# A change to a kernel

A Trainium2 kernel in Tile for eight cores. Each change is traced through the code before it is run; then its result is given, and at the end why.

## The inputs

From the reference program:

~~~python
D_MODEL = 1024
BATCH = 1
SEQ = 1024
DEPTH = 1
HEAD_DIM = 64
SWA_Q_HEADS = 8
SWA_KV_HEADS = 2
SWA_GROUP = SWA_Q_HEADS // SWA_KV_HEADS
WINDOW = 128
BLOCK = 128
FOX_HEADS = 8
SWA_WIDTH = SWA_Q_HEADS * HEAD_DIM
SWA_KV_WIDTH = SWA_KV_HEADS * HEAD_DIM
FOX_WIDTH = FOX_HEADS * HEAD_DIM
NUM_BUCKETS = 32
MAX_DISTANCE = 128
PEER_HEADS = 8
N_KEYS = 128
N_EXPERTS = N_KEYS * N_KEYS
PEER_TOPK = 16
PEER_QDIM = 128
PEER_HALF = PEER_QDIM // 2
PEER_CHUNK = 128
N_MOD = 6
EPS = 1e-6
NEG = -1e30
IN_SPLITS = (SWA_WIDTH, SWA_KV_WIDTH, SWA_KV_WIDTH, FOX_WIDTH, FOX_WIDTH, FOX_WIDTH, FOX_HEADS, D_MODEL, D_MODEL)
IN_WIDTH = sum(IN_SPLITS)
IN_OFFSETS = tuple(int(o) for o in np.cumsum(IN_SPLITS)[:-1])
kernel_name = "gated_swa_fox_peer_hybrid"
_drawn_inputs = setup_float32
def setup_float32(seed: int = 0) -> dict:
    key = jax.random.key(0)
    ks = jax.random.split(key, 20)
    f32 = jnp.float32
    nrm = lambda k, shape, s: jax.random.normal(k, shape, f32) * s
    return {
        "x": nrm(ks[0], (BATCH, SEQ, D_MODEL), 1.0),
        "c": nrm(ks[1], (BATCH, D_MODEL), 1.0),
        "norm_mix_g": 1.0 + nrm(ks[2], (DEPTH, D_MODEL), 0.02),
        "norm_ffn_g": 1.0 + nrm(ks[3], (DEPTH, D_MODEL), 0.02),
        "w_ada": nrm(ks[4], (DEPTH, D_MODEL, N_MOD * D_MODEL), 0.5 * D_MODEL ** -0.5),
        "b_ada": nrm(ks[5], (DEPTH, N_MOD * D_MODEL), 0.02),
        "w_in": nrm(ks[6], (DEPTH, D_MODEL, IN_WIDTH), D_MODEL ** -0.5),
        "b_forget": 2.0 + nrm(ks[7], (DEPTH, FOX_HEADS), 0.5),
        "sinks": nrm(ks[8], (DEPTH, SWA_Q_HEADS), 0.5),
        "w_branch_a": nrm(ks[9], (DEPTH, SWA_WIDTH, D_MODEL), SWA_WIDTH ** -0.5),
        "w_branch_b": nrm(ks[10], (DEPTH, FOX_WIDTH, D_MODEL), FOX_WIDTH ** -0.5),
        "w_out": nrm(ks[11], (DEPTH, D_MODEL, D_MODEL), D_MODEL ** -0.5),
        "rel_bias": nrm(ks[12], (NUM_BUCKETS, SWA_Q_HEADS), 0.5),
        "w_query": nrm(ks[13], (DEPTH, D_MODEL, PEER_HEADS * PEER_QDIM), D_MODEL ** -0.5),
        "sub_keys": nrm(ks[14], (DEPTH, PEER_HEADS, 2, N_KEYS, PEER_HALF), PEER_HALF ** -0.5),
        "expert_down": nrm(ks[15], (DEPTH, N_EXPERTS, D_MODEL), D_MODEL ** -0.5),
        "expert_up": nrm(ks[16], (DEPTH, N_EXPERTS, D_MODEL), 0.3),
        "final_norm_g": 1.0 + nrm(ks[17], (D_MODEL,), 0.02),
    }
def setup_float32(seed=0):
    import zlib
    import numpy as np
    out = dict(_drawn_inputs(seed))
    spreads = {}
    factors = {'norm_mix_g': 8.0,
     'norm_ffn_g': 7.541,
     'b_ada': 4.055,
     'b_forget': 2.716,
     'sinks': 104.297,
     'rel_bias': 3.675,
     'final_norm_g': 22.616}
    for name, (base, spread) in spreads.items():
        noise = np.random.default_rng([zlib.crc32(name.encode()), seed]).standard_normal(out[name].shape)
        drawn = base * np.exp(spread * noise) if base else spread * noise
        out[name] = __import__('jax').numpy.asarray(drawn.astype(out[name].dtype))
    for name, factor in factors.items():
        out[name] = (out[name] * factor).astype(out[name].dtype)
    return out
def setup_inputs():
    return {k: jnp.asarray(v).astype(jnp.bfloat16) for k, v in setup_float32(0).items()}
~~~

## The kernel

This version passes the check below. Parts that the changes do not touch are left out, as marked.

~~~python
from contextlib import ExitStack
import numpy as np
import concourse.bass as bass
from concourse import mybir
from concourse.kernels.custom_comms import mesh
F32 = mybir.dt.float32
BF = mybir.dt.bfloat16
HF = mybir.dt.float16
I32 = mybir.dt.int32
ALU = mybir.AluOpType
ACTF = mybir.ActivationFunctionType
AX = mybir.AxisListType
RG = [list(range(8))]
CORES = ("core_a", "core_b", "hbm")
NEG = -1e30
def input_shard_spec():
    return {
        "w_ada": (None, None, CORES),
        "b_ada": (None, CORES),
        "b_forget": (None, CORES),
        "sinks": (None, CORES),
        "rel_bias": (None, CORES),
        "expert_down": (None, CORES, None),
        "expert_up": (None, CORES, None),
    }
def _bucket_table():
    d = np.clip(255 - np.arange(384), 0, 127)
    large = 16 + (np.log(np.maximum(d, 1) / 16) / np.log(128 / 16) * 16).astype(np.int32)
    large = np.minimum(large, 31)
    b = np.where(d < 16, d, large)
    dist = 255 - np.arange(384)
    valid = (dist >= 0) & (dist < 128)
    onehot = (np.arange(32)[:, None] == b[None, :]) & valid[None, :]
    mask = np.where(valid, 0.0, NEG)
    rev = (382 - np.arange(384)) % 384
    onehot = np.stack([onehot, onehot[:, rev]], axis=1)
    mask = np.stack([mask, mask[rev]])
    return np.concatenate([onehot.astype(np.float32), mask[None].astype(np.float32)])
CAND = [(a, b) for a in range(16) for b in range(16) if (a + 1) * (b + 1) <= 16]
def _cand_groups():
    groups, off = [], 0
    for a0, na, nb in ((0, 1, 16), (1, 1, 8), (2, 1, 5), (3, 1, 4), (4, 1, 3), (5, 3, 2), (8, 8, 1)):
        groups.append((a0, na, nb, off))
        off += na * nb
    return groups, off
def kernel(tc, ins, outs):
    nc = tc.nc
    out = outs[0]
    PE, DVE, ACT, POOL, SP = nc.tensor, nc.vector, nc.scalar, nc.gpsimd, nc.sync
    PSUM = bass.MemoryType.PSUM
    pid = nc.sync.partition_id()
    import ml_dtypes
    bf16 = ml_dtypes.bfloat16
    groups, ncand = _cand_groups()
    codes = np.zeros(64, np.int32)
    for a0, na, nb, off in groups:
        for i in range(na):
            for b in range(nb):
                codes[off + i * nb + b] = (a0 + i) * 16 + b
    c_irep = nc.inline_tensor(np.repeat(np.arange(128), 8).astype(np.float16)[None, :], name="c_irep")
    eye = np.eye(128)
    c_id = nc.inline_tensor(
        np.concatenate([eye.astype(np.float16).view(np.int16), eye.astype(bf16).view(np.int16)], axis=1), name="c_id"
    )
    tri_ = (np.arange(128)[:, None] <= np.arange(128)[None, :]).astype(np.float32)
    pq_ = (np.arange(128)[:, None] // 8 == np.arange(128)[None, :] // 8).astype(np.float32)
    cz = np.where(tri_.T > 0, 0.0, NEG)
    rows = lambda v: np.broadcast_to(v[None, :], (128, v.size))
    c_w = nc.inline_tensor(
        np.concatenate(
            [
# ... lines 72 to 76 left out
                rows(np.arange(16).astype(np.float16).view(np.int32)),
                np.stack([cz, cz.T], axis=1).astype(bf16).reshape(128, 256).view(np.int32),
            ],
            axis=1,
        ),
        name="c_w",
    )
    selt = np.zeros((33, 8, 128))
    for tb in range(8):
        selt[[tb, 8 + tb, 16 + tb], tb, :] = 1.0
    c_r = nc.inline_tensor(
        np.concatenate([_bucket_table().reshape(33, 768), selt.reshape(33, 1024)], axis=1).astype(bf16), name="c_r"
    )
    scr = nc.dram_tensor("bias_scr", [2, 128, 384], BF)
    es = ExitStack()
    P0 = es.enter_context(tc.tile_pool(name="p0", bufs=1))
    PS = es.enter_context(tc.tile_pool(name="ps", bufs=1, space=PSUM))
    def psa(shape, dt, name):
        return PS.tile(shape, dt, name=name, tag="a", bufs=2)
    def psb(shape, dt, name):
        return PS.tile(shape, dt, name=name, tag="b", bufs=3)
    def psf(shape, dt, name):
        return PS.tile(shape, dt, name=name, tag="f", bufs=1)
    FA = es.enter_context(ExitStack())
    fa = FA.enter_context(tc.tile_pool(name="fa", bufs=1))
    X1 = FA.enter_context(ExitStack())
    x1 = X1.enter_context(tc.tile_pool(name="x1", bufs=1))
    MS = es.enter_context(ExitStack())
    ET = mybir.EngineType
    MS.enter_context(tc.manual_schedule(engines={ET.PE, ET.Activation, ET.SP, ET.DVE}))
    crow = x1.tile([8, 128], BF, name="crow")
    SP.dma_start(crow[:], ins["c"][0].rearrange("(k p) -> k p", p=128))
    xown = fa.tile([128, 1024], BF, name="xown")
    SP.dma_start(xown[:], ins["x"][0, bass.ds(pid * 128, 128), :])
    cid = P0.tile([128, 256], mybir.dt.int16, name="cid")
    SP.dma_start(cid[:], c_id[:])
    identh, identb = cid[:, 0:128].bitcast(HF), cid[:, 128:256].bitcast(BF)
    wada = x1.tile([128, 8, 768], BF, name="wada")
    for n in range(2):
        SP.dma_start(wada[:, n * 4 : n * 4 + 4], ins["w_ada"][0, n * 512 : (n + 1) * 512, :].rearrange("(k p) n -> p k n", p=128))
    bada = x1.tile([6, 128], BF, name="bada")
    SP.dma_start(bada[:], ins["b_ada"][0].rearrange("(j p) -> j p", p=128))
    win = ins["w_in"][0].rearrange("(k p) n -> p k n", p=128)
    wa = fa.tile([128, 8, 641], BF, name="wa")
    kvh = pid // 4
    wsrc = (768 + pid * 64, pid * 64, 1280 + pid * 64, 512 + kvh * 64, 1792 + pid * 64, 640 + kvh * 64)
    for n in (4, 5):
        SP.dma_start(wa[:, :, n * 64 : (n + 1) * 64], win[:, :, bass.ds(wsrc[n], 64)])
    SP.dma_start(wa[:, :, 384:385], win[:, :, bass.ds(2304 + pid, 1)])
    for n in (0, 1):
        SP.dma_start(wa[:, :, n * 64 : (n + 1) * 64], win[:, :, bass.ds(wsrc[n], 64)])
    cr = fa.tile([33, 1792], BF, name="cr")
    SP.dma_start(cr[:], c_r[:])
    cw = P0.tile([128, 712], I32, name="cw")
    ident, tri, pq = [cw[:, n * 128 : (n + 1) * 128].bitcast(F32) for n in range(3)]
# ... lines 132 to 136 left out
    gv = x1.tile([24, 128], BF, name="gv")
# ... lines 138 to 140 left out
    relb = x1.tile([33, 128], BF, name="relb")
    POOL.memset(relb[:], 1.0)
    rel = x1.tile([32, 1], BF, name="rel")
    POOL.dma_start(rel[:], ins["rel_bias"][:, :])
    bfo = fa.tile([128, 1], BF, name="bfo")
    POOL.dma_start(bfo[:], ins["b_forget"][0].partition_broadcast(128))
    snk = fa.tile([128, 1], BF, name="snk")
    POOL.dma_start(snk[:], ins["sinks"][0].partition_broadcast(128))
    onesf = P0.tile([128, 128], F32, name="onesf")
    DVE.memset(onesf[:], 1.0)
    onesb = P0.tile([128, 128], HF, name="onesb")
    DVE.memset(onesb[:], 1.0)
    mhalf = P0.tile([128, 2], F32, name="mhalf")
    POOL.memset(mhalf[:, 0:1], -0.5)
    POOL.memset(mhalf[:, 1:2], 1e-6)
    mcol = fa.tile([128, 16, 66], HF, name="mcol")
    DVE.memset(mcol[:], 0.0)
    vsb = fa.tile([128, 8, 2, 65], HF, name="vsb")
    DVE.memset(vsb[:], 1.0)
    qF, kF, qS, kS = [fa.tile([66, 1024], HF, name=n) for n in ("qF", "kF", "qS", "kS")]
    DVE.memset(kF[64:66, :], 64.0)
    DVE.memset(kS[64:66, :], 64.0)
    wab = fa.tile([128, 8, 1024], BF, name="wab", tag="wab", bufs=1)
    wout = fa.tile([128, 8, 1024], BF, name="wout")
    cf = x1.tile([8, 128], F32, name="cf")
# ... lines 166 to 168 left out
    chl = x1.tile([8, 2, 128], HF, name="chl")
# ... lines 170 to 174 left out
    cT = x1.tile([128, 8, 2], HF, name="cT")
    DVE.tensor_copy(cT[:].rearrange("p k c -> p c k"), pc[:])
    ssq = x1.tile([128, 2], F32, name="ssq")
    junk = x1.tile([128, 1024], BF, name="junk")
    ACT.activation(junk[:], xown[:], ACTF.Square, accum_out=ssq[:, 0:1])
    DVE.tensor_scalar(ssq[:, 1:2], ssq[:, 0:1], 1.0 / 1024, 1e-6, ALU.mult, ALU.add)
    rr = x1.tile([128, 1], F32, name="rr")
    POOL.tensor_tensor(rr[:], ssq[:, 1:2], mhalf[:, 0:1], ALU.pow)
    xn = x1.tile([128, 1024], HF, name="xn")
# ... lines 184 to 187 left out
    xnT = x1.tile([128, 8, 128], HF, name="xnT")
# ... lines 189 to 195 left out
    msum = x1.tile([128, 6], F32, name="msum")
    DVE.tensor_reduce(msum[:], pm[:], AX.X, ALU.add)
    DVE.tensor_tensor(msum[:], msum[:], pmb[:], ALU.add)
    modT = P0.tile([128, 48], F32, name="modT")
# ... lines 200 to 202 left out
    hT = P0.tile([128, 8, 8, 128], HF, name="hT", tag="hT", bufs=1)
# ... lines 204 to 219 left out
    gT = P0.tile([128, 24], F32, name="gT")
    DVE.tensor_copy(gT[:], pg[:])
    brow = fa.tile([128, 2, 384], BF, name="brow")
    bias = fa.tile([128, 2, 256], BF, name="bias")
    ACT.preload_act_table_set("natural_log_exp_and_others")
    A1 = P0.tile([128, 8], F32, name="A1")
    DVE.scalar_tensor_tensor(A1[:], modT[:, 8:16], 1.0, gT[:, 0:8], ALU.add, ALU.mult)
    sh1, sh2, gt2 = modT[:, 0:8], modT[:, 24:32], modT[:, 40:48]
    ws = fa.tile([128, 8, 641], HF, name="ws")
    def scale_w(c0, c1, on_act):
        for k in range(8):
            if k in on_act:
                ACT.activation(ws[:, k, c0:c1], wa[:, k, c0:c1], ACTF.Copy, scale=A1[:, k : k + 1])
            else:
                DVE.tensor_scalar(ws[:, k, c0:c1], wa[:, k, c0:c1], A1[:, k : k + 1], None, ALU.mult)
    scale_w(256, 385, (1, 4, 7))
    sh1h = fa.tile([128, 8], HF, name="sh1h")
    DVE.tensor_copy(sh1h[:], sh1)
    shb = x1.tile([128, 8, 128], HF, name="shb")
    DVE.tensor_copy(shb[:], sh1h[:].unsqueeze(2).to_broadcast([128, 8, 128]))
    pvb = psb([128, 129], F32, "pvb")
    for k in range(8):
        PE.matmul(pvb[:], shb[:, k, :], wa[:, k, 256:385], start=k == 0, stop=k == 7)
    ACT.copy(relb[0:32, :], rel[:].to_broadcast([32, 128]))
    for n in range(2):
        pb_ = psb([128, 384], F32, "pb_")
        PE.matmul(pb_[:], relb[:], oh[:, n, :], start=True, stop=True)
        ACT.copy(brow[:, n, :], pb_[:])
    for n in range(2):
        SP.dma_start(scr[n], brow[:, n, :])
    for n in range(2):
        SP.dma_start(wa[:, :, 385 + n * 128 : 513 + n * 128], win[:, :, bass.ds(2312 + n * 1024 + pid * 128, 128)])
    for n in range(2):
        SP.dma_start(bias[:, n, :], scr[n].flatten()[127 : 127 + 383 * 128].rearrange("(q j) -> q j", j=383)[:, 0:256])
    SP.dma_start(wab[0:64, :, :], ins["w_branch_b"][0].rearrange("(h p) n -> p h n", p=64))
    SP.dma_start(wab[64:128, :, :], ins["w_branch_a"][0].rearrange("(h p) n -> p h n", p=64))
    SP.dma_start(wout[:], ins["w_out"][0].rearrange("(k p) n -> p k n", p=128))
    scale_w(0, 128, (1, 4, 7))
    vb = fa.tile([128, 129], F32, name="vb")
    DVE.tensor_copy(vb[:], pvb[:])
    nbf = fa.tile([128, 1], F32, name="nbf")
    DVE.scalar_tensor_tensor(nbf[:], vb[:, 128:129], -1.0, bfo[:], ALU.mult, ALU.subtract)
    A2 = P0.tile([128, 8], F32, name="A2")
    DVE.scalar_tensor_tensor(A2[:], modT[:, 32:40], 1.0, gT[:, 8:16], ALU.add, ALU.mult)
    gt1 = P0.tile([128, 8], F32, name="gt1")
    DVE.tensor_scalar(gt1[:], modT[:, 16:24], 0.5, None, ALU.mult)
    X1.close()
    x2p = FA.enter_context(tc.tile_pool(name="x2p", bufs=1))
    sks = x2p.tile([128, 8, 2, 64], BF, name="sks")
    SP.dma_start(sks[:], ins["sub_keys"][0].rearrange("h c k d -> k h c d"))
    WdT = P0.tile([128, 8, 2048], BF, name="WdT")
    wds = []
    for i in range(16):
        wd = P0.tile([128, 1024], BF, name="wd", tag="wd", bufs=4)
        SP.dma_start(wd[:], ins["expert_down"][0, i * 128 : (i + 1) * 128, :])
        wds.append(wd)
    nwd = [0]
    wd_open = []
    def wd_pe(n):
        for i in range(nwd[0], min(16, nwd[0] + n)):
            pwd = (psb if i % 2 else psf)([128, 8, 128], BF, "pwd")
            for d in range(8):
                PE.transpose(pwd[:, d, :], wds[i][:, d * 128 : (d + 1) * 128], identb)
            wd_open.append((i, pwd))
            nwd[0] = i + 1
    def wd_out(engines):
        for i, pwd in wd_open:
            e = engines[i % len(engines)]
            (e.copy if e is ACT else e.tensor_copy)(WdT[:, :, i * 128 : (i + 1) * 128], pwd[:])
        wd_open.clear()
    def wd_transpose(n, engines=(DVE, ACT)):
        for _ in range(n):
            wd_pe(1)
            wd_out(engines)
    for i in range(6):
        PE.matmul(warm[:], wada[:, i, 0:128], wada[:, i, 0:512], start=True, stop=True)
    nz = x2p.tile([128, 8], F32, name="nz")
    for t2 in range(4):
        if t2 == 2:
            scale_w(128, 256, (1, 4, 7))
        pv = psb([128, 2, 256], F32, "pv")
        for j in range(2):
            for k in range(8):
                PE.matmul(pv[:, j, 0:129], hT[:, t2 * 2 + j, k, :], ws[:, k, 256:385], start=k == 0, stop=k == 7)
        for j in range(2):
            DVE.tensor_tensor(
                vsb[:, t2 * 2 + j, :, 0:64],
                pv[:, j, 0:128].rearrange("p (c e) -> p c e", c=2),
                vb[:, 0:128].rearrange("p (c e) -> p c e", c=2),
                ALU.add,
            )
        DVE.tensor_scalar(nz[:, t2 * 2 : t2 * 2 + 2], pv[:, :, 128], -1.0, nbf[:], ALU.mult, ALU.add)
    cb = fa.tile([128, 4], F32, name="cb")
    def col_bias(ms, scales):
        pcb = psf([128, 4], F32, "pcb")
        for m in ms:
            c0 = (0, 128, 385, 513)[m]
            for k in range(8):
                PE.matmul(pcb[:, m : m + 1], wa[:, k, c0 : c0 + 128], sh1h[:, k : k + 1], start=k == 0, stop=k == 7)
        for m, sc in zip(ms, scales):
            DVE.tensor_scalar(cb[:, m : m + 1], pcb[:, m : m + 1], sc, None, ALU.mult)
    col_bias((0, 1), (0.125, 1.0))
    az = x2p.tile([128, 8], F32, name="az")
# ... lines 323 to 326 left out
    pre = x2p.tile([128, 8], F32, name="pre")
    DVE.memset(pre[:, 0:1], 0.0)
    DVE.tensor_tensor_scan(pre[:, 1:8], az[:, 0:7], az[:, 0:7], 0.0, ALU.add, ALU.bypass)
    ACT.preload_act_table_set("exp_and_others")
    def qk(hf, ms=(0, 1), mid=None):
        sl = slice(hf * 512, (hf + 1) * 512)
        for m in ms:
# ... lines 334 to 350 left out
    nm = x2p.tile([128, 16], F32, name="nm")
    def swa_max(qt):
        lo = 0 if qt else 128
        pw = psb([128, 256], F32, "pw")
        PE.matmul(pw[:, lo:], qS[0:64, qt * 128 : qt * 128 + 128], kS[0:64, (qt - 1) * 128 + lo : qt * 128 + 128], start=True, stop=True)
        sw = x2p.tile([128, 256], HF, name="sw", tag="sw", bufs=1)
        with nc.allow_low_precision("only the row maximum is used"):
            DVE.tensor_tensor_reduce(sw[:, lo:], pw[:, lo:], bias[:, 0, lo:], -1.0, 3e38, ALU.add, ALU.min, nm[:, 8 + qt : 9 + qt])
    def shifts_d(a, b):
        DVE.tensor_scalar(mcol[:, a:b, 64], nm[:, a:b], 1.0 / 64, None, ALU.mult)
        DVE.scalar_tensor_tensor(mcol[:, a:b, 65], nm[:, a:b], 1.0 / 64, mcol[:, a:b, 64], ALU.mult, ALU.subtract)
    def shifts_p(a, b, q, eng):
        n = b - a
        pmx = psb([66, n, 128], HF, "pmx")
        for i in range(n):
            PE.transpose(pmx[:, i, :], mcol[:, a + i, :], identh)
        dst = q[64:66, (a % 8) * 128 : (a % 8 + n) * 128]
        (eng.copy if eng is ACT else eng.tensor_copy)(dst, pmx[64:66].rearrange("p a b -> p (a b)"))
    def fox_max(qt):
        n = (qt + 1) * 128
        ps = psa([128, 1024], F32, "ps")
        for c0 in range(0, n, 512):
            c1 = min(n, c0 + 512)
            PE.matmul(ps[:, c0:c1], qF[0:64, qt * 128 : n], kF[0:64, c0:c1], start=True, stop=c1 != n)
        PE.matmul(ps[:, n - 128 : n], identb, causal[:, 0, :], start=False, stop=True)
        sf = x2p.tile([128, 1024], HF, name="sf", tag="sf", bufs=1)
        with nc.allow_low_precision("only the row maximum is used"):
            DVE.tensor_tensor_reduce(sf[:, :n], ps[:, :n], nF[:, :n], -1.0, 3e38, ALU.add, ALU.min, nm[:, qt : qt + 1])
    pf0 = x2p.tile([128, 4, 512], HF, name="pf0")
    pf1 = x2p.tile([128, 8, 512], HF, name="pf1")
    pS = x2p.tile([128, 8, 256], HF, name="pS")
    oT = x2p.tile([128, 8, 128], HF, name="oT", tag="oT", bufs=1)
    gsend = x2p.tile([128, 8, 2, 128], HF, name="gsend")
    esk = x2p.tile([128, 8], F32, name="esk")
    def fox_probs(hf, pF_, kb):
        q0 = max(kb * 128, hf * 512)
        n = (hf + 1) * 512 - q0
        ps = psb([128, 512], F32, "pst")
        diag = kb * 128 >= hf * 512
        PE.matmul(ps[:, 0:n], kF[:, kb * 128 : (kb + 1) * 128], qF[:, q0 : q0 + n], start=True, stop=not diag)
        if diag:
            PE.matmul(ps[:, 0:128], identb, causal[:, 1, :], start=False, stop=True)
        ACT.activation(pF_[:, kb, 512 - n :], ps[:, 0:n], ACTF.Exp, bias=fcol[:, kb : kb + 1])
    def swa_probs(k2):
        pw = psb([128, 2, 256], F32, "pw2")
        for j in range(2):
            kb = k2 * 2 + j
            n = 256 if kb < 7 else 128
            PE.matmul(pw[:, j, 0:n], kS[:, kb * 128 : (kb + 1) * 128], qS[:, kb * 128 : kb * 128 + n], start=True, stop=False)
            PE.matmul(pw[:, j, 0:n], identb, bias[:, 1, 0:n], start=False, stop=True)
        if k2 < 3:
            ACT.activation(pS[:, k2 * 2 : k2 * 2 + 2, :], pw[:], ACTF.Exp)
        else:
            ACT.activation(pS[:, 6, :], pw[:, 0, :], ACTF.Exp)
            ACT.activation(pS[:, 7, 0:128], pw[:, 1, 0:128], ACTF.Exp)
    def outputs(q0, nq, pF_):
# ... lines 407 to 415 left out
        rden = x2p.tile([128, 4, 2], F32, name="rden", tag="rden", bufs=2)
# ... lines 417 to 419 left out
        osb = x2p.tile([128, 4, 2, 64], HF, name="osb", tag="osb", bufs=2)
# ... lines 421 to 427 left out
    def outputs_t(q0, nq, osb):
        pot = psb([128, 4, 128], HF, "pot")
        for j in range(nq):
            PE.transpose(pot[:, j, :], osb[:, j].rearrange("p a b -> p (a b)"), identh)
        DVE.tensor_copy(oT[:, q0 : q0 + nq, :], pot[:, 0:nq, :])
    def gate_steps():
        for hf in range(2):
            for g in range(2):
                pgt = (psa if hf > g else psf)([128, 4, 128], F32, "pgt")
                for k in range(8):
                    PE.matmul(pgt[:], ws[:, k, 385 + g * 128 : 513 + g * 128], hT[:, hf * 4 : hf * 4 + 4, k, :], start=k == 0, stop=k == 7)
                    if k == 7:
                        ACT.activation(gsend[:, hf * 4 : hf * 4 + 4, g, :], pgt[:], ACTF.Tanh, scale=0.5, bias=cb[:, 2 + g : 3 + g])
                    yield
    gsteps = gate_steps()
    def fill(n):
        for _ in range(n):
            next(gsteps, None)
# ... lines 446 to 449 left out
    fcol = x2p.tile([128, 8], F32, name="fcol")
    DVE.tensor_copy(fcol[:], pfc[:])
    f3 = x2p.tile([128, 3, 8], BF, name="f3")
    fr = x2p.tile([128, 2, 8], F32, name="fr")
# ... lines 454 to 457 left out
    f3T = x2p.tile([24, 128], BF, name="f3T")
    def forget_t():
        pf3 = psf([24, 128], BF, "pf3")
        PE.transpose(pf3[:], f3[:].rearrange("p a b -> p (a b)"), identb)
        DVE.tensor_copy(f3T[:], pf3[:])
# ... lines 463 to 468 left out
    nF = x2p.tile([128, 1024], F32, name="nF", tag="nF", bufs=1)
    ACT.copy(nF[:], pF[:].rearrange("p a b -> p (a b)"))
    nsnk = x2p.tile([128, 1], F32, name="nsnk")
    DVE.tensor_scalar(nsnk[:], snk[:], -1.0, None, ALU.mult)
    def mid_a():
        swa_max(0)
        swa_max(1)
# ... lines 476 to 495 left out
    shifts_p(8, 16, qS, ACT)
    ACT.activation(esk[:], nm[:, 8:16], ACTF.Exp, bias=snk[:])
    fox_max(6)
    fox_probs(0, pf0, 2)
# ... lines 500 to 512 left out
    for kb in range(1, 6):
# ... lines 514 to 521 left out
    gate = x2p.tile([128, 8, 2, 128], HF, name="gate")
# ... lines 523 to 526 left out
    osb2 = outputs(6, 2, pf1)
    pxt = psf([128, 8, 128], BF, "pxt")
    for d in range(8):
        PE.transpose(pxt[:, d, :], xown[:, d * 128 : (d + 1) * 128], identb)
    xT = x2p.tile([128, 8, 128], F32, name="xT")
    ACT.copy(xT[:], pxt[:])
    outputs_t(4, 2, osb1)
    outputs_t(6, 2, osb2)
    oR = x2p.tile([128, 8, 128], HF, name="oR")
    mesh.tile_mesh_alltoall_device(tc, oR[:], oT[:], replica_groups=RG, stream="m")
    ACT.preload_act_table_set("natural_log_exp_and_others")
    pks = psb([128, 8, 128], BF, "pks")
    for h in range(8):
        PE.transpose(pks[:, h, :], sks[:, h].rearrange("p c d -> p (c d)"), identb)
    skT = P0.tile([128, 8, 128], BF, name="skT")
    DVE.tensor_copy(skT[:], pks[:])
    wd_transpose(4)
    mixh = x2p.tile([128, 8, 128], HF, name="mixh")
    for d2 in range(4):
        pbr = psa([128, 2, 4, 128], F32, "pbr")
        for d in (d2 * 2, d2 * 2 + 1):
            for h in range(8):
                for br in range(2):
                    lo = br * 64
                    PE.matmul(pbr[:, br, d % 2, :], wab[lo : lo + 64, h, d * 128 : (d + 1) * 128], oR[lo : lo + 64, h, :], start=h == 0, stop=h == 7)
        sl = slice(d2 * 2, d2 * 2 + 2)
        mx = [x2p.tile([128, 2, 128], HF, name="mx", tag="mx", bufs=4) for _ in range(2)]
        for br in range(2):
            DVE.scalar_tensor_tensor(mx[br][:], gate[:, sl, 1 - br, :], 1.0, pbr[:, br, 0:2, :], ALU.add, ALU.mult)
        DVE.tensor_tensor(mixh[:, sl, :], mx[0][:], mx[1][:], ALU.add)
    wq = fa.tile([128, 8, 1024], BF, name="wq", tag="wab", bufs=1)
    ACT.dma_start(wq[:], ins["w_query"][0].rearrange("(k p) n -> p k n", p=128))
    x2T = xT
    sq = x2p.tile([128, 8, 128], HF, name="sq", tag="oT", bufs=1)
    pss = psf([128, 128], F32, "pss")
    for d0, d1 in ((0, 3), (3, 5), (5, 7), (7, 8)):
        pou = psb([128, 4, 128], F32, "pou")
        order = [(d, k) for d in range(d0, d1) for k in range(8)] if d0 else [(d, k) for k in range(8) for d in range(d0, d1)]
        for n, (d, k) in enumerate(order):
            st, sp_ = (k == 0, k == 7) if d0 else (n == 0, n == len(order) - 1)
            PE.matmul(pou[:, d - d0, :], wout[:, k, d * 128 : (d + 1) * 128], mixh[:, k, :], start=st, stop=sp_)
        for d in range(d0, d1):
            DVE.scalar_tensor_tensor(x2T[:, d, :], pou[:, d - d0, :], gt1[:, d : d + 1], xT[:, d, :], ALU.mult, ALU.add)
            ACT.activation(sq[:, d, :], x2T[:, d, :], ACTF.Square, scale=1.0 / 32)
    for d in range(8):
        PE.matmul(pss[:], onesb[:], sq[:, d, :], start=d == 0, stop=d == 7)
    r2 = x2p.tile([128, 128], F32, name="r2")
    ACT.activation(r2[:], pss[:], ACTF.Ln, bias=mhalf[:, 1:2])
    ACT.activation(r2[:], r2[:], ACTF.Exp, scale=-0.5)
    wd_pe(2)
    x2n = x2p.tile([128, 8, 128], F32, name="x2n", tag="nF", bufs=1)
    h2 = P0.tile([128, 8, 128], HF, name="h2")
    for hf in range(2):
        sl = slice(hf * 4, hf * 4 + 4)
        DVE.tensor_tensor(x2n[:, sl, :], x2T[:, sl, :], r2[:].unsqueeze(1).to_broadcast([128, 4, 128]), ALU.mult)
    for d in (0, 1, 2, 4):
        ACT.activation(h2[:, d, :], x2n[:, d, :], ACTF.Identity, bias=sh2[:, d : d + 1], scale=A2[:, d : d + 1])
    for d in (3, 5, 6, 7):
        DVE.tensor_scalar(h2[:, d, :], x2n[:, d, :], A2[:, d : d + 1], sh2[:, d : d + 1], ALU.mult, ALU.add)
    wd_out((DVE, ACT))
    h2all = P0.tile([128, 8, 8, 128], HF, name="h2all", tag="hT", bufs=1)
    mesh.tile_mesh_allgather_device(
        tc, h2all[:].rearrange("p r k t -> p r (k t)"), h2[:].rearrange("p k t -> p (k t)"), "R p f -> S p R f", replica_groups=RG, stream="f"
    )
    pqh = [psa([128, 4, 128], F32, "pqh") for _ in range(2)]
    qry = P0.tile([128, 8, 128], HF, name="qry")
    for h in range(8):
        for k in (0, 1, 3, 2, 5, 6, 4, 7):
            PE.matmul(pqh[h // 4][:, h % 4, :], wq[:, k, h * 128 : (h + 1) * 128], h2[:, k, :], start=k == 0, stop=k == 7)
        if h % 4 == 3:
            ACT.copy(qry[:, h - 3 : h + 1, :], pqh[h // 4][:])
    ses = []
    for half in range(2):
        se = P0.tile([128, 8, 128], I32, name="se", tag="t4", bufs=2)
        for p in range(2):
            psc = psb([128, 4, 128], F32, "psc")
            for h in range(4):
                PE.matmul(
                    psc[:, h, :],
                    qry[p * 64 : (p + 1) * 64, half * 4 + h, :],
                    skT[p * 64 : (p + 1) * 64, half * 4 + h, :],
                    start=True,
                    stop=True,
                )
            DVE.scalar_tensor_tensor(
                se[:, p * 4 : p * 4 + 4, :],
                psc[:].bitcast(I32),
                -128,
                iota.unsqueeze(1).to_broadcast([128, 4, 128]),
                ALU.bitwise_and,
                ALU.bitwise_or,
            )
        ses.append(se)
    x2h = P0.tile([128, 128, 8], HF, name="x2h")
    ACT.copy(x2h[:].rearrange("p t q -> p q t"), x2T[:])
    gfb = P0.tile([128, 2, 16, 8], F32, name="gfb")
    POOL.tensor_copy(gfb[:, 0], gt2.unsqueeze(1).to_broadcast([128, 16, 8]))
    POOL.tensor_copy(gfb[:, 1], gT[:, 16:24].unsqueeze(1).to_broadcast([128, 16, 8]))
    x2r = P0.tile([128, 8, 128], F32, name="x2r")
    gfr = P0.tile([128, 2, 128], F32, name="gfr")
    def own_rows():
        px2 = psb([128, 8, 128], HF, "px2")
        for c in range(8):
            PE.transpose(px2[:, c, :], x2h[:, c * 16 : (c + 1) * 16, :].rearrange("p t q -> p (t q)"), identh)
        ACT.copy(x2r[:], px2[:])
        pgf = psb([128, 2, 128], F32, "pgf")
        for n in range(2):
            PE.transpose(pgf[:, n, :], gfb[:, n].rearrange("p t q -> p (t q)"), ident)
        ACT.copy(gfr[:], pgf[:])
    top1 = P0.tile([128, 2, 8, 16], F32, name="top1")
    MS.close()
    FA.close()
    MS.enter_context(tc.manual_schedule(engines={ET.PE, ET.Activation, ET.SP, ET.DVE}))
    pr = es.enter_context(tc.tile_pool(name="pr", bufs=1))
    irep = pr.tile([128, 128, 8], HF, name="irep")
    SP.dma_start(irep[:].rearrange("p a b -> p (a b)"), c_irep[0].partition_broadcast(128))
    Wu = pr.tile([128, 16, 1024], BF, name="Wu")
    for i in range(4):
        SP.dma_start(Wu[:, i * 4 : (i + 1) * 4, :], ins["expert_up"][0, i * 512 : (i + 1) * 512, :].rearrange("(a p) n -> p a n", p=128))
    ge = pr.tile([128, 16, 8, 128], HF, name="ge")
    def down(i):
        pd = psa([128, 1024], F32, "pd")
        for k in range(8):
            rhs = h2all[:, :, k, :].rearrange("p r (c t) -> p c r t", t=16)
            for hf in range(2):
                PE.matmul(
                    pd[:, hf * 512 : (hf + 1) * 512],
                    WdT[:, k, i * 128 : (i + 1) * 128],
                    rhs[:, hf * 4 : (hf + 1) * 4],
                    start=k == 0,
                    stop=k == 7,
                )
        ACT.activation(ge[:, i].rearrange("p c x -> p (c x)"), pd[:], ACTF.Gelu)
    def top16(vals, dsts, width, tag):
        for g in range(0, len(vals), 4):
            tmp = []
            for v, t in zip(vals[g : g + 4], dsts[g : g + 4]):
                DVE.max(t[:, 0:8], v)
            for v, t in zip(vals[g : g + 4], dsts[g : g + 4]):
                w = P0.tile([128, width], F32, name="tmp", tag=tag, bufs=4)
                DVE.match_replace(w[:], t[:, 0:8], v, NEG)
                tmp.append(w)
            for w, t in zip(tmp, dsts[g : g + 4]):
                DVE.max(t[:, 8:16], w[:])
# ... lines 671 to 677 left out
    il = pr.tile([128, 256], I32, name="il")
    DVE.tensor_scalar(il[:], top1[:].rearrange("p c h k -> p (c h k)").bitcast(I32), 127, None, ALU.bitwise_and)
    ilh = pr.tile([128, 2, 8, 16], HF, name="ilh")
    DVE.tensor_copy(ilh[:].rearrange("p c h k -> p (c h k)"), il[:])
    cand = pr.tile([128, 8, 64], F32, name="cand", tag="t2", bufs=2)
    POOL.memset(cand[:], NEG)
    for a0, na, nb, off in groups:
        dst = cand[:, :, off : off + na * nb].rearrange("p h (a b) -> p h a b", a=na)
        DVE.tensor_tensor(
            dst,
            top1[:, 0, :, a0 : a0 + na].unsqueeze(3).to_broadcast([128, 8, na, nb]),
            top1[:, 1, :, 0:nb].unsqueeze(2).to_broadcast([128, 8, na, nb]),
            ALU.add,
        )
    ce = pr.tile([128, 8, 64], I32, name="ce", tag="t2", bufs=2)
    DVE.scalar_tensor_tensor(
        ce[:], cand[:].bitcast(I32), -256, code.unsqueeze(1).to_broadcast([128, 8, 64]), ALU.bitwise_and, ALU.bitwise_or
    )
    top = pr.tile([128, 8, 16], F32, name="top")
    top16([ce[:, h, :].bitcast(F32) for h in range(8)], [top[:, h, :] for h in range(8)], 64, "tmp")
    ex = pr.tile([128, 8, 16], F32, name="ex")
    DVE.tensor_tensor(ex[:], top[:], top[:, :, 0:1].to_broadcast([128, 8, 16]), ALU.subtract)
    ti = top[:].rearrange("p h k -> p (h k)").bitcast(I32)
    abi = pr.tile([128, 2, 128], I32, name="abi")
    DVE.tensor_scalar(abi[:, 0, :], ti, 4, 15, ALU.logical_shift_right, ALU.bitwise_and)
    DVE.tensor_scalar(abi[:, 1, :], ti, 15, None, ALU.bitwise_and)
    abh = pr.tile([128, 2, 128], HF, name="abh")
    DVE.tensor_copy(abh[:], abi[:])
    lists = pr.tile([128, 3, 128], HF, name="lists")
    for c in range(2):
        eq = P0.tile([128, 128, 16], HF, name="eq", tag="t4", bufs=2)
# ... lines 709 to 714 left out
        eqv = eq[:].rearrange("p (h k) a -> p h k a", h=8)
        DVE.tensor_tensor(eqv, eqv, ilh[:, c, :, :].unsqueeze(2).to_broadcast([128, 8, 16, 16]), ALU.mult)
        with nc.allow_low_precision("sum of one nonzero index below 128"):
            DVE.tensor_reduce(lists[:, c, :], eq[:], AX.X, ALU.add)
    NB0, NB1 = 4, 6
    for i in range(NB0):
        down(i)
        wd_transpose(1, (ACT,))
        if i == 1:
            own_rows()
    ACT.activation(ex[:], ex[:], ACTF.Exp)
    zs = pr.tile([128, 8], F32, name="zs")
    DVE.tensor_reduce(zs[:], ex[:], AX.X, ALU.add)
    DVE.reciprocal(zs[:], zs[:])
    DVE.tensor_tensor(lists[:, 2, :].rearrange("p (h k) -> p h k", h=8), ex[:], zs[:].unsqueeze(2).to_broadcast([128, 8, 16]), ALU.mult)
    for i in range(NB0, NB1):
        down(i)
        wd_transpose(2, (ACT,))
    plt = psb([128, 3, 128], HF, "plt")
    for n in range(3):
        PE.transpose(plt[:, n, :], lists[:, n, :], identh)
    lT = pr.tile([128, 3, 128], HF, name="lT")
    DVE.tensor_copy(lT[:], plt[:])
    Gr, Gss = [None] * 8, [None] * 8
    def gates_half(j):
        c, hf = j // 2, j % 2
        tsl = slice(j * 8, (j + 1) * 8)
        bc = lambda n: lT[:, n, tsl].unsqueeze(1).to_broadcast([128, 128, 8])
        U = pr.tile([128, 128, 8], HF, name="U", tag="U", bufs=2)
        V = pr.tile([128, 128, 8], HF, name="V", tag="V", bufs=2)
        DVE.tensor_tensor(U[:], bc(0), irep[:], ALU.is_equal)
        DVE.tensor_tensor(V[:], bc(1), irep[:], ALU.is_equal)
        DVE.tensor_tensor(V[:], V[:], bc(2), ALU.mult)
        if hf == 0:
            Gss[c] = pr.tile([128, 128, 16], HF, name="Gs", tag="Gs", bufs=2)
        for q in range(2):
            pG = (psf if (j * 2 + q) % 4 == 3 else psb)([128, 4, 128], F32, "pG")
            for t in range(4):
                PE.matmul(pG[:, t, :], V[:, :, q * 4 + t], U[:, :, q * 4 + t], start=True, stop=True)
            t0 = hf * 8 + q * 4
            ACT.copy(Gss[c][:, :, t0 : t0 + 4].rearrange("p i t -> p t i"), pG[:])
    def gates_send(c):
        G = pr.tile([128, 8, 256], HF, name="G", tag="G", bufs=6)
        mesh.tile_mesh_alltoall_device(tc, G[:], Gss[c][:].rearrange("p (s i) t -> p s (i t)", s=8), replica_groups=RG, stream="x")
        Gr[c] = G
    def apply_gates(c, i0, i1):
        gec = ge[:, i0:i1, c, :].rearrange("p i (r t) -> p i r t", t=16)
        DVE.tensor_tensor(gec, gec, Gr[c][:].rearrange("p r (i t) -> p i r t", t=16)[:, i0:i1], ALU.mult)
    j = 0
    for i in range(NB1, 16):
        down(i)
        if nwd[0] < 16:
            wd_transpose(1, (ACT,))
        for _ in range(2):
            if j < 16:
                gates_half(j)
                j += 1
                if j % 2 == 0 and j // 2 <= 6:
                    gates_send(j // 2 - 1)
        if i == 14:
            apply_gates(0, 0, 12)
    apply_gates(0, 12, 16)
    gates_send(6)
    def finish_a(c):
        pe_ = pr.tile([128, 128], F32, name="pe_", tag="pe_", bufs=2)
        if c == 7:
            psum_ = psf([128, 128], F32, "psum_")
            for r in range(8):
                PE.matmul(psum_[:], identh, prcs[c][:, r, :], start=r == 0, stop=r == 7)
            DVE.tensor_tensor(pe_[:], psum_[:], gfr[:, 0, :], ALU.mult)
        else:
            DVE.tensor_reduce(pe_[:], prcs[c][:].rearrange("p r d -> p d r"), AX.X, ALU.add)
            DVE.tensor_tensor(pe_[:], pe_[:], gfr[:, 0, :], ALU.mult)
        DVE.tensor_tensor(pe_[:], pe_[:], x2r[:, c, :], ALU.add)
        fs = pr.tile([128, 2], F32, name="fs", tag="fs", bufs=2)
        fj = pr.tile([128, 128], F32, name="fj", tag="fj", bufs=1)
        DVE.tensor_tensor_reduce(fj[:], pe_[:], pe_[:], 1.0 / 1024, 0.0, ALU.mult, ALU.add, fs[:, 0:1])
        return pe_, fs
    def finish_b(c, pe_, fs):
        pfs = psf([128, 1], F32, "pfs")
        PE.matmul(pfs[:], pq, fs[:, 0:1], start=True, stop=True)
        DVE.tensor_scalar(fs[:, 1:2], pfs[:], 1e-6, None, ALU.add)
        mh = pr.tile([128, 1], F32, name="mh", tag="mh", bufs=2)
        POOL.tensor_tensor(mh[:], fs[:, 1:2], mhalf[:, 0:1], ALU.pow)
        fo = pr.tile([128, 128], BF, name="fo", tag="fo", bufs=2)
        DVE.scalar_tensor_tensor(fo[:], pe_[:], mh[:], gfr[:, 1, :], ALU.mult, ALU.mult)
        fa_ = pr.tile([128, 1024], BF, name="fa_", tag="fa_", bufs=2)
        mesh.tile_mesh_einops_device(tc, fa_[:], fo[:], repeat="R (p q) d -> S (R p) (q d)", sizes={"q": 8}, replica_groups=RG, stream="f")
        SP.dma_start(out[0].rearrange("(s c p) n -> c s p n", c=8, p=16)[c], fa_[:])
    prcs = [None] * 8
    for c in range(8):
        pu = (psa([128, 512], F32, "pu0"), psb([128, 512], F32, "pu1"))
        fin = None
        for i in range(16):
            if c and i == 8:
                fin = finish_a(c - 1)
            if fin and i == 14:
                finish_b(c - 1, *fin)
            for hf in range(2):
                PE.matmul(pu[hf][:], ge[:, i, c, :], Wu[:, i, hf * 512 : (hf + 1) * 512], start=i == 0, stop=i == 15)
            if c == 0 and i == 0:
                apply_gates(1, 0, 16)
                gates_send(7)
        part = P0.tile([128, 1024], HF, name="part", tag="t4", bufs=2)
        ACT.copy(part[:, 0:512], pu[0][:])
        DVE.tensor_copy(part[:, 512:1024], pu[1][:])
        prcs[c] = pr.tile([128, 8, 128], HF, name="prc", tag="t2", bufs=2)
        mesh.tile_mesh_alltoall_device(
            tc, prcs[c][:], part[:], "R (S p) (q d) -> S (p q) R d", sizes={"q": 8}, replica_groups=RG, stream="m"
        )
        if c + 2 < 8:
            apply_gates(c + 2, 0, 16)
    finish_b(7, *finish_a(7))
    MS.close()
    es.close()
~~~

## The check

Each version is built for the chip and then run in the instruction-level simulator with its race detector on. The run must end, and the outputs must be finite and agree with the reference within bounds. A version can fail by a data race, a semaphore race, a deadlock, NaN or inf, wrong values, a read of memory that it has not written, or a refusal by the build. The simulator fills memory that was never written with NaN and refuses most reads of bytes that still belong to an earlier tile. Tile gives a tile its slot at its first write; tiles of one tag take their slots in the order in which the code first writes them, while other ready work may be reordered; a deadlock over slots is found when the kernel is built.

## Change 1, to the kernel above

~~~diff
--- before.py
+++ after.py
@@ -13,6 +13,10 @@
 RG = [list(range(8))]
 CORES = ("core_a", "core_b", "hbm")
 NEG = -1e30
+NC = 6
+NG = (8 - NC) * 16
+GB = 5
+UB = 8
 def input_shard_spec():
     return {
         "w_ada": (None, None, CORES),
@@ -20,8 +24,6 @@
         "b_forget": (None, CORES),
         "sinks": (None, CORES),
         "rel_bias": (None, CORES),
-        "expert_down": (None, CORES, None),
-        "expert_up": (None, CORES, None),
     }
 def _bucket_table():
     d = np.clip(255 - np.arange(384), 0, 127)
@@ -87,6 +89,7 @@
     c_r = nc.inline_tensor(
         np.concatenate([_bucket_table().reshape(33, 768), selt.reshape(33, 1024)], axis=1).astype(bf16), name="c_r"
     )
+    hrows = nc.dram_tensor("h_rows", [NG, 1024], HF)
     scr = nc.dram_tensor("bias_scr", [2, 128, 384], BF)
     es = ExitStack()
     P0 = es.enter_context(tc.tile_pool(name="p0", bufs=1))
@@ -271,7 +274,7 @@
     wds = []
     for i in range(16):
         wd = P0.tile([128, 1024], BF, name="wd", tag="wd", bufs=4)
-        SP.dma_start(wd[:], ins["expert_down"][0, i * 128 : (i + 1) * 128, :])
+        SP.dma_start(wd[:], ins["expert_down"][0, bass.ds(pid * 2048 + i * 128, 128), :])
         wds.append(wd)
     nwd = [0]
     wd_open = []
@@ -538,7 +541,7 @@
     pks = psb([128, 8, 128], BF, "pks")
     for h in range(8):
         PE.transpose(pks[:, h, :], sks[:, h].rearrange("p c d -> p (c d)"), identb)
-    skT = P0.tile([128, 8, 128], BF, name="skT")
+    skT = P0.tile([128, 8, 128], BF, name="skT", tag="hx", bufs=3)
     DVE.tensor_copy(skT[:], pks[:])
     wd_transpose(4)
     mixh = x2p.tile([128, 8, 128], HF, name="mixh")
@@ -575,7 +578,7 @@
     ACT.activation(r2[:], r2[:], ACTF.Exp, scale=-0.5)
     wd_pe(2)
     x2n = x2p.tile([128, 8, 128], F32, name="x2n", tag="nF", bufs=1)
-    h2 = P0.tile([128, 8, 128], HF, name="h2")
+    h2 = P0.tile([128, 8, 128], HF, name="h2", tag="hx", bufs=3)
     for hf in range(2):
         sl = slice(hf * 4, hf * 4 + 4)
         DVE.tensor_tensor(x2n[:, sl, :], x2T[:, sl, :], r2[:].unsqueeze(1).to_broadcast([128, 4, 128]), ALU.mult)
@@ -589,7 +592,7 @@
         tc, h2all[:].rearrange("p r k t -> p r (k t)"), h2[:].rearrange("p k t -> p (k t)"), "R p f -> S p R f", replica_groups=RG, stream="f"
     )
     pqh = [psa([128, 4, 128], F32, "pqh") for _ in range(2)]
-    qry = P0.tile([128, 8, 128], HF, name="qry")
+    qry = P0.tile([128, 8, 128], HF, name="qry", tag="hx", bufs=3)
     for h in range(8):
         for k in (0, 1, 3, 2, 5, 6, 4, 7):
             PE.matmul(pqh[h // 4][:, h % 4, :], wq[:, k, h * 128 : (h + 1) * 128], h2[:, k, :], start=k == 0, stop=k == 7)
@@ -617,6 +620,12 @@
                 ALU.bitwise_or,
             )
         ses.append(se)
+    phr = psb([NG, 8, 128], HF, "phr")
+    for k in range(8):
+        PE.transpose(phr[:, k, :], h2[:, k, NC * 16 :], identh)
+    hrow = P0.tile([NG, 1024], HF, name="hrow", tag="hx", bufs=3)
+    ACT.copy(hrow[:], phr[:].rearrange("p k d -> p (k d)"))
+    SP.dma_start(hrows[:], hrow[:])
     x2h = P0.tile([128, 128, 8], HF, name="x2h")
     ACT.copy(x2h[:].rearrange("p t q -> p q t"), x2T[:])
     gfb = P0.tile([128, 2, 16, 8], F32, name="gfb")
@@ -642,21 +651,22 @@
     SP.dma_start(irep[:].rearrange("p a b -> p (a b)"), c_irep[0].partition_broadcast(128))
     Wu = pr.tile([128, 16, 1024], BF, name="Wu")
     for i in range(4):
-        SP.dma_start(Wu[:, i * 4 : (i + 1) * 4, :], ins["expert_up"][0, i * 512 : (i + 1) * 512, :].rearrange("(a p) n -> p a n", p=128))
-    ge = pr.tile([128, 16, 8, 128], HF, name="ge")
+        SP.dma_start(Wu[:, i * 4 : (i + 1) * 4, :], ins["expert_up"][0, bass.ds(pid * 2048 + i * 512, 512), :].rearrange("(a p) n -> p a n", p=128))
+    ge = pr.tile([128, 16, NC, 128], HF, name="ge")
     def down(i):
-        pd = psa([128, 1024], F32, "pd")
+        pd = psa([128, 2, 512], F32, "pd")
+        n = NC // 2
         for k in range(8):
             rhs = h2all[:, :, k, :].rearrange("p r (c t) -> p c r t", t=16)
             for hf in range(2):
                 PE.matmul(
-                    pd[:, hf * 512 : (hf + 1) * 512],
+                    pd[:, hf, 0 : n * 128],
                     WdT[:, k, i * 128 : (i + 1) * 128],
-                    rhs[:, hf * 4 : (hf + 1) * 4],
+                    rhs[:, hf * n : (hf + 1) * n],
                     start=k == 0,
                     stop=k == 7,
                 )
-        ACT.activation(ge[:, i].rearrange("p c x -> p (c x)"), pd[:], ACTF.Gelu)
+        ACT.activation(ge[:, i].rearrange("p (f c) x -> p f (c x)", f=2), pd[:, :, 0 : n * 128], ACTF.Gelu)
     def top16(vals, dsts, width, tag):
         for g in range(0, len(vals), 4):
             tmp = []
@@ -735,7 +745,7 @@
         PE.transpose(plt[:, n, :], lists[:, n, :], identh)
     lT = pr.tile([128, 3, 128], HF, name="lT")
     DVE.tensor_copy(lT[:], plt[:])
-    Gr, Gss = [None] * 8, [None] * 8
+    Gr, Gss = [None] * NC, [None] * NC
     def gates_half(j):
         c, hf = j // 2, j % 2
         tsl = slice(j * 8, (j + 1) * 8)
@@ -754,30 +764,86 @@
             t0 = hf * 8 + q * 4
             ACT.copy(Gss[c][:, :, t0 : t0 + 4].rearrange("p i t -> p t i"), pG[:])
     def gates_send(c):
-        G = pr.tile([128, 8, 256], HF, name="G", tag="G", bufs=6)
+        G = pr.tile([128, 8, 256], HF, name="G", tag="G", bufs=GB)
         mesh.tile_mesh_alltoall_device(tc, G[:], Gss[c][:].rearrange("p (s i) t -> p s (i t)", s=8), replica_groups=RG, stream="x")
         Gr[c] = G
     def apply_gates(c, i0, i1):
         gec = ge[:, i0:i1, c, :].rearrange("p i (r t) -> p i r t", t=16)
         DVE.tensor_tensor(gec, gec, Gr[c][:].rearrange("p r (i t) -> p i r t", t=16)[:, i0:i1], ALU.mult)
+    tok = slice(NC * 16, 128)
+    eidx = pr.tile([128, NG], I32, name="eidx")
+    DVE.scalar_tensor_tensor(eidx[:], lT[:, 0, tok], 128.0, lT[:, 1, tok], ALU.mult, ALU.add)
+    lg = pr.tile([128, NG], F32, name="lg")
+    wv = pr.tile([128, NG], HF, name="wv")
+    yT = pr.tile([128, NG, 8], HF, name="yT")
+    Dg, xb, Ug, py = {}, {}, {}, {}
+    def rows_of(table, t, dst):
+        POOL.indirect_dma_start(
+            out=dst[:],
+            out_offset=None,
+            in_=ins[table][0],
+            in_offset=bass.IndirectOffsetOnAxis(ap=eidx[:, t : t + 1].bitcast(mybir.dt.uint32), axis=0),
+        )
+    def g_down(t):
+        if t < NG:
+            xb[t] = P0.tile([128, 1024], HF, name="xb", tag="hx", bufs=3)
+            SP.dma_start(xb[t][:], hrows[t].partition_broadcast(128))
+            Dg[t] = P0.tile([128, 1024], BF, name="Dg", tag="wd", bufs=4)
+            rows_of("expert_down", t, Dg[t])
+    def g_dot(t):
+        if t < NG:
+            prod = pr.tile([128, 1024], HF, name="prod", tag="prod", bufs=2)
+            DVE.tensor_tensor(prod[:], Dg[t][:], xb[t][:], ALU.mult)
+            ACT.activation(prod[:], prod[:], ACTF.Copy, accum_out=lg[:, t : t + 1])
+            g_down(t + 3)
+    def g_weights(g):
+        sl = slice(g * 8, g * 8 + 8)
+        ACT.activation(lg[:, sl], lg[:, sl], ACTF.Gelu)
+        DVE.tensor_tensor(wv[:, sl], lg[:, sl], lT[:, 2, NC * 16 + g * 8 : NC * 16 + g * 8 + 8], ALU.mult)
+    def g_rows(t):
+        if t < NG:
+            Ug[t] = pr.tile([128, 1024], BF, name="Ug", tag="Ug", bufs=UB)
+            rows_of("expert_up", t, Ug[t])
+    def g_up(t):
+        g = t // 8
+        if t % 8 == 0:
+            py[g] = psb([128, 8, 8], F32, "py")
+        for k in range(8):
+            PE.matmul(py[g][:, t % 8, k : k + 1], Ug[t][:, k * 128 : (k + 1) * 128], wv[:, t : t + 1], start=True, stop=True)
+        if t % 8 == 7:
+            ACT.copy(yT[:, g * 8 : g * 8 + 8, :], py[g][:])
+    for t in range(3):
+        g_down(t)
     j = 0
     for i in range(NB1, 16):
         down(i)
         if nwd[0] < 16:
             wd_transpose(1, (ACT,))
-        for _ in range(2):
-            if j < 16:
+        for _ in range(2 if i < 8 else 1):
+            if j < 2 * NC:
                 gates_half(j)
                 j += 1
-                if j % 2 == 0 and j // 2 <= 6:
+                if j % 2 == 0 and j // 2 <= GB:
                     gates_send(j // 2 - 1)
+        g_dot(2 * (i - NB1))
+        g_dot(2 * (i - NB1) + 1)
+        if i == 10:
+            g_weights(0)
+            for t in range(min(8, UB)):
+                g_rows(t)
         if i == 14:
+            g_weights(1)
             apply_gates(0, 0, 12)
     apply_gates(0, 12, 16)
-    gates_send(6)
+    if GB < NC:
+        gates_send(GB)
     def finish_a(c):
         pe_ = pr.tile([128, 128], F32, name="pe_", tag="pe_", bufs=2)
-        if c == 7:
+        if c >= NC:
+            pyt = psf([128, 128], HF, "pyt")
+            PE.transpose(pyt[:], yT[:, (c - NC) * 16 : (c - NC) * 16 + 16, :].rearrange("p t q -> p (t q)"), identh)
+            DVE.tensor_tensor(pe_[:], pyt[:], gfr[:, 0, :], ALU.mult)
+        elif c == NC - 1:
             psum_ = psf([128, 128], F32, "psum_")
             for r in range(8):
                 PE.matmul(psum_[:], identh, prcs[c][:, r, :], start=r == 0, stop=r == 7)
@@ -801,8 +867,24 @@
         fa_ = pr.tile([128, 1024], BF, name="fa_", tag="fa_", bufs=2)
         mesh.tile_mesh_einops_device(tc, fa_[:], fo[:], repeat="R (p q) d -> S (R p) (q d)", sizes={"q": 8}, replica_groups=RG, stream="f")
         SP.dma_start(out[0].rearrange("(s c p) n -> c s p n", c=8, p=16)[c], fa_[:])
-    prcs = [None] * 8
-    for c in range(8):
+    extra = {}
+    at = lambda c, i, f, *a: extra.setdefault((c, i), []).append((f, a))
+    nd = 2 * (16 - NB1)
+    for t in range(nd, NG):
+        at((t - nd) // 5, (t - nd) % 5 * 3, g_dot, t)
+    for t in range(NG):
+        cu, iu = (0, 1, 2, 4)[t // 8], t % 8 * 2 + 1
+        at(cu, iu, g_up, t)
+        at(cu, iu, g_rows, t + UB)
+    at(1, 0, g_weights, 2)
+    at(2, 10, g_weights, 3)
+    ge_fin = {}
+    at(3, 3, lambda: ge_fin.update(a=finish_a(NC)))
+    at(3, 11, lambda: finish_b(NC, *ge_fin["a"]))
+    at(5, 3, lambda: ge_fin.update(b=finish_a(NC + 1)))
+    at(5, 11, lambda: finish_b(NC + 1, *ge_fin["b"]))
+    prcs = [None] * NC
+    for c in range(NC):
         pu = (psa([128, 512], F32, "pu0"), psb([128, 512], F32, "pu1"))
         fin = None
         for i in range(16):
@@ -812,9 +894,12 @@
                 finish_b(c - 1, *fin)
             for hf in range(2):
                 PE.matmul(pu[hf][:], ge[:, i, c, :], Wu[:, i, hf * 512 : (hf + 1) * 512], start=i == 0, stop=i == 15)
+            for f, a in extra.get((c, i), ()):
+                f(*a)
             if c == 0 and i == 0:
                 apply_gates(1, 0, 16)
-                gates_send(7)
+                if GB + 1 < NC:
+                    gates_send(GB + 1)
         part = P0.tile([128, 1024], HF, name="part", tag="t4", bufs=2)
         ACT.copy(part[:, 0:512], pu[0][:])
         DVE.tensor_copy(part[:, 512:1024], pu[1][:])
@@ -822,8 +907,8 @@
         mesh.tile_mesh_alltoall_device(
             tc, prcs[c][:], part[:], "R (S p) (q d) -> S (p q) R d", sizes={"q": 8}, replica_groups=RG, stream="m"
         )
-        if c + 2 < 8:
+        if c + 2 < NC:
             apply_gates(c + 2, 0, 16)
-    finish_b(7, *finish_a(7))
+    finish_b(NC - 1, *finish_a(NC - 1))
     MS.close()
     es.close()
~~~

### Trace

1. The hunks, in order.
 - Constants: NC=6, NG=32, GB=5, UB=8.
 - The expert tables lose their sharding, so each core holds all 16384 rows. The `wd` and `Wu` loads add `pid * 2048`.
 - New DRAM tensor `h_rows` [32,1024].
 - `skT`, `h2`, `qry` move to tag `hx`, bufs=3, with new `hrow` and `xb`.
 - `phr` is a `psb` tile of [32,8,128] fp16. `ge` shrinks to 6 chunks and `pd` becomes [128,2,512].
 - `G` has 5 buffers. `eidx`, `lg`, `wv`, `yT`, `prod`, `Ug` are new in `pr`, and `Dg` joins tag `wd`.
 - Gather, dot and up steps are spread by `extra`. `finish_a` has a branch for chunks 6 and 7, and the loops end at NC.

2. Sharded loads. `bass.ds(pid * 2048 + i * 128, 128)` ends at 7*2048+15*128+128 = 16384. `Wu` ends at 7*2048+1536+512 = 16384. Both are in bounds, and `pid` is a sync value used on SP.

3. Is h in `hrows` in the table's feature order? `h2[:, k, p-token]` holds feature k*128+partition. Each transpose takes [128,32] to [32,128], and `phr` is 32 partitions by 2048 B, one bank. `hrow` therefore holds features 0..1023 in order for tokens 96..127. The SP write of `hrows` precedes the reads of `hrows[t]`, which Tile tracks as it does for `scr`. This holds.

4. Tag `hx`. First writes run `skT`, `h2`, `qry`, `hrow`, `xb0`, `xb1`, `xb2`.
 - `hrow` needs `skT` released, after the `psc` matmuls, which are earlier on PE.
 - The three `xb` tiles follow the readers of `qry`, those of `h2` (allgather, `pqh`, `phr`) and the `hrows` store.
 - `xb3` is asked for by `g_down(3)` after `g_dot(0)`'s multiply, the last reader of `xb0`. No cycle.

5. The `hrows` store sits on SP behind the 16 `wd` loads. Can that lock? `wd15` needs `wd11` transposed. The counts are 4+2 = 6, then 10 after i=3, then 12 at i=4. Nothing on PE or ACT up to `down(4)` waits for `hrows`, `irep` or `Wu`. SP then continues and the store lands before the `xb` loads.

6. Tag `wd`. `Dg0` and `Dg1` replace `wd12` and `wd13`, transposed at i=5 (count 14). `Dg2` replaces `wd14`, transposed at i=6, and `wd15` is transposed at i=7. `g_down(2)` comes earlier in code than that transpose, but its gather is on POOL, while PE reaches the transpose before DVE needs `Dg2` at i=7. `Dg3` is needed at i=7 by `g_dot(3)`, after that step's transpose. `Dg4` follows `g_dot(0)`. No cycle in the printed lines.

7. Gather operands. `eidx = lT0*128 + lT1` is at most 127*128+127 = 16383, exact in the DVE's fp32. `U` selects with list 0 along i and `V` with list 1 on the partition, so expert i*128+j agrees. GPSIMD is the indirect DMA engine; the destination is SBUF with no repeated row, bf16 to bf16. Legal.

8. Dot and weight timing. In the down loop t = 0..19. At i=10, t up to 9 is done and `g_weights(0)` needs 7. At i=14, t up to 17 is done and it needs 15. Extras: t=20..24 at c=0, i=0,3,..12; t=25..29 at c=1; t=30,31 at c=2, i=0,3. `g_weights(2)` at (1,0) needs 23, and `g_weights(3)` at (2,10) needs 31. All hold. `accum_out` is fp32; the fp16 products of ordinary size leave small rounding.

9. Up side. `g_up(0)` is at (0,1), `g_up(7)` at (0,15), `g_up(31)` at (4,15). `g_rows(t+8)` reuses `Ug[t]` after its eight matmuls. `py` is 64 fp32 columns in one bank. Every matmul there has `start=True`; by the Trainium skill's page on PSUM that clears bits and not data, and no column accumulates, so earlier columns stay. `py` plus `pu1` take two or three `psb` slots. `finish_a(6)` at (3,3) needs groups 0 and 1, and `finish_a(7)` at (5,3) needs group 3, complete at (4,15). `pe_` and `fs` have at most two live: (3,3) and (3,8), then reads at 11 and 14. The transpose of `yT` gives (t q) rows, matching `gfr` and `x2r`.

10. Down and gates. `pd[:, hf, 0:384]` keeps each output in a bank, and `(f c)` gives chunk hf*3+c. j is 4 after i=7 and 12 after i=15. Sends 0..4 occur by i=13, and send 5 reuses G0 after `apply_gates(0, 12, 16)`. Sends 6 and 7 are gone along with their uses. Closed.

11. SBUF space. `P0` totals the same as before: `hx` is 3*2048, replacing three 2048 tiles. Change in `pr`: `Ug` 8*2048 = 16384, `prod` 4096, `yT` 512, `lg` 128, `eidx` 128, `wv` 64; minus `ge` 8192 and `G` 4096. Net +9024 B.

12. The totals, per partition.
 - `P0`: cid 512, cw 2848, onesf 512, onesb 256, mhalf 32, modT 192, hT 16384, gT 96, A1/A2/gt1 96, WdT 32768, wd 8192, hx 6144, t4 8192, x2h 2048, gfb 1024, x2r 4096, gfr 1024, top1 1024. That is 85440, plus tmp. With the left-out call at width 128 in the same tag, tmp is 2048, giving 87488; with only the printed width it is 1024.
 - `pr` after: irep 2048, Wu 32768, ge 24576, il/ilh 1536, t2 4096, top/ex/abi/abh/lists/zs 3360, lT 768, U/V 8192, Gs 8192, G 20480, the small new tiles 832, prod 4096, Ug 16384, pe_/fs/fj/mh/fo 2176, fa_ 4096. That is 133600.
 - Sum 221088, or 220064 with the smaller tmp. Before: 212064 or 211040.

13. Does that fit? The Trainium skill's SBUF page gives 224 KiB active and about 208 KiB usable after the 16 KiB descriptor scratch: 212992 B. The earlier kernel lies just under this; the new sum is over by 7072 to 8096 B. `pr` is opened over closed `FA`, but `P0` stays open beneath it, so both count. The scratch is the SWDGE ring, which the new gathers also use. The left-out lines can only add tiles. Only a smaller carveout than stated would save it: 229376 B would hold the sum.

14. Weighing. Data flow, slot order, PSUM and indices close. The riskiest new access otherwise is `Dg2` waiting on `wd14`, closed by `wd_transpose(1, (ACT,))` at i=6. What remains is the space sum, which exceeds the stated usable size and would be met at the build. The forecast is a refusal for lack of SBUF space, with real doubt about the exact limit.

Verdict before the run: the build refuses it (chance of passing: 40 in 100).

### Result

The version was refused by the build.

~~~text
ValueError: Not enough space for pool "pr" with 130.46875 kb per partition, max_allocated=0 in MemoryType.SB. There was 122.40625 kb per partition left
Pool allocated at kernel.py:731
~~~

## Trying a fix

Steps 12 and 13 found it: `pr` needs 130.46875 kb, the trace's 133600 B, against 122.40625 kb (125344 B) left. The repair must free 8256 B. `UB = 4` frees 8192; one `prod` buffer frees 2048, and both keep the gathered path.

~~~diff
--- before.py
+++ after.py
@@ -17,5 +17,5 @@
 NG = (8 - NC) * 16
 GB = 5
-UB = 8
+UB = 4
 def input_shard_spec():
     return {
@@ -793,5 +793,5 @@
     def g_dot(t):
         if t < NG:
-            prod = pr.tile([128, 1024], HF, name="prod", tag="prod", bufs=2)
+            prod = pr.tile([128, 1024], HF, name="prod", tag="prod", bufs=1)
             DVE.tensor_tensor(prod[:], Dg[t][:], xb[t][:], ALU.mult)
             ACT.activation(prod[:], prod[:], ACTF.Copy, accum_out=lg[:, t : t + 1])
~~~

`pr` falls to 123360 B, 1984 B inside the space left. `g_rows` still covers every token: 0 to 3 first, then `t + 4` after `g_up(t)` has read its slot. The single `prod` waits only for the preceding ACT sum. Neither wait closes a cycle. The remaining risk is a fault hidden by the refusal, such as `Dg2` being asked for before the transpose that frees `wd14`, or the gathers beside the collectives. Chance of passing: 77 in 100.

The patched version passed the check.

The pass confirms that `pr` now fits and that `Dg2` and the gathers beside the collectives raised no second fault in the check; the patched version was not run on a chip. The patch cures the fault. It gives up gather lookahead, from eight `Ug` rows to four, and the overlap of one product with the previous ACT sum. Writing the product into `xb[t]` could free `prod` entirely, untested.

## Why change 1 failed

The rule comes from the message and from step 12's matching total: a pool must fit in the bytes of each partition that are left to it, here with every tag counted at its full `bufs`.

Before the change these lines were protected by a narrow margin. `P0` is level across the change, since `hx` holds three 2048 B slots where `skT`, `h2` and `qry` stood. The earlier `pr` was 124576 B, with 768 B to spare. Net growth of 9024 B takes that margin and leaves the shortage of 8256 B. The Trainium skill's SBUF page, with 224 KiB less 16 KiB of scratch, agrees with a limit of this size.

On a chip. The build refuses this version, so no program exists and nothing reaches a chip.

The trace in hindsight. The forecast was right. Step 12 decided it: its total for `pr` is the message's.

Step 12, "Sum 221088, or 220064": the larger is right, since its 87488 B for `P0` and the 125344 B left make 212832 B, about 208 KiB. Of its "Before: 212064 or 211040" the larger is likewise right. Step 13, "over by 7072 to 8096 B": the shortage is 8256. The 160 B between 8096 and 8256 lie in step 13's 212992 B, which is that much above 212832 B, not in the `P0` list at its larger `tmp`, whose width was a guess about left-out lines; the message does not say what holds the 160 B.

The result settles that `pr` does not fit; the message gives the room left to `pr`, not the total. Steps 5 and 6 rest on the printed `wd_transpose` calls, with other lines left out; the patched version keeps that order and passed. No second fault showed.

To carry over. When a change adds tiles to a pool, add each new tag's `bufs` times slot bytes, subtract what shrinks, and hold the net against the room left; here 768 B met 9024 B of growth.
